# A change to a kernel

A Trainium2 kernel in Tile for eight cores. Each change is traced through the code before it is run; then its result is given, and at the end why.

## The inputs

From the reference program:

~~~python
D_MODEL = 1024
BATCH = 1
SEQ = 256
DEPTH = 4
N_MIXERS = 3
EPS = 1e-6
N_NORMS = 6
D_FF = 2816
CONV_W = 3
ATT_HEADS = 16
ATT_HD = 64
DILATION_PAIRS = ((128, 1), (512, 4), (2048, 16))
N_GROUPS = len(DILATION_PAIRS)
ATT_BLOCK = 128
ROPE_THETA = 500000.0
ROT_DIM = ATT_HD // 4
ML_HEADS = 4
ML_DQK = 128
ML_DV = D_MODEL // ML_HEADS
ML_CHUNK = 64
ML_PROJ = 2 * ML_HEADS * ML_DQK + 2 * ML_HEADS * ML_DV + 2 * ML_HEADS
N_CONV_LAYERS = (DEPTH + 2) // 3
N_ATTN_LAYERS = (DEPTH + 1) // 3
N_MLSTM_LAYERS = DEPTH // 3
kernel_name = "hybrid_conv_dilattn_mlstm_macaron"
_drawn_inputs = setup_float32
def setup_float32(seed: int = 0) -> dict:
    key = jax.random.key(0)
    ks = jax.random.split(key, 18)
    D = D_MODEL
    def w(k, shape, fan_in):
        return jax.random.normal(k, shape, jnp.float32) * fan_in ** -0.5
    return {
        "x": jax.random.normal(ks[0], (BATCH, SEQ, D), jnp.float32),
        "norm_g": 1.0 + 0.05 * jax.random.normal(ks[1], (DEPTH, N_NORMS, D), jnp.float32),
        "ffn1_wg": w(ks[2], (DEPTH, D, D_FF), D),
        "ffn1_wu": w(ks[3], (DEPTH, D, D_FF), D),
        "ffn1_wd": w(ks[4], (DEPTH, D_FF, D), D_FF),
        "ffn2_wg": w(ks[5], (DEPTH, D, D_FF), D),
        "ffn2_wu": w(ks[6], (DEPTH, D, D_FF), D),
        "ffn2_wd": w(ks[7], (DEPTH, D_FF, D), D_FF),
        "conv_w_in": w(ks[8], (N_CONV_LAYERS, D, 3 * D), D),
        "conv_k": w(ks[9], (N_CONV_LAYERS, CONV_W, D), CONV_W),
        "conv_w_out": w(ks[10], (N_CONV_LAYERS, D, D), D),
        "attn_w_in": w(ks[11], (N_ATTN_LAYERS, D, N_GROUPS * 3 * ATT_HEADS * ATT_HD), D),
        "attn_w_out": w(ks[12], (N_ATTN_LAYERS, ATT_HEADS * ATT_HD, D), ATT_HEADS * ATT_HD),
        "mlstm_w_in": w(ks[13], (N_MLSTM_LAYERS, D, ML_PROJ), D),
        "mlstm_b_i": 0.01 * jax.random.normal(ks[14], (N_MLSTM_LAYERS, ML_HEADS), jnp.float32),
        "mlstm_b_f": jnp.linspace(3.0, 6.0, ML_HEADS, dtype=jnp.float32)[None, :]
                     + 0.01 * jax.random.normal(ks[15], (N_MLSTM_LAYERS, ML_HEADS), jnp.float32),
        "mlstm_w_out": w(ks[16], (N_MLSTM_LAYERS, ML_HEADS * ML_DV, D), ML_HEADS * ML_DV),
    }
def setup_float32(seed=0):
    import zlib
    import numpy as np
    out = dict(_drawn_inputs(seed))
    spreads = {}
    factors = {'mlstm_b_i': 56.402}
    for name, (base, spread) in spreads.items():
        noise = np.random.default_rng([zlib.crc32(name.encode()), seed]).standard_normal(out[name].shape)
        drawn = base * np.exp(spread * noise) if base else spread * noise
        out[name] = __import__('jax').numpy.asarray(drawn.astype(out[name].dtype))
    for name, factor in factors.items():
        out[name] = (out[name] * factor).astype(out[name].dtype)
    return out
def setup_inputs():
    return {k: jnp.asarray(v).astype(jnp.bfloat16) for k, v in setup_float32(0).items()}
~~~

## The kernel

This version passes the check below. Parts that the changes do not touch are left out, as marked.

~~~python
import collections
import ml_dtypes
import numpy as np
import concourse.bass as bass
from concourse import mybir
BF = mybir.dt.bfloat16
F32 = mybir.dt.float32
I32 = mybir.dt.int32
ACT = mybir.ActivationFunctionType
OP = mybir.AluOpType
AX = mybir.AxisListType
GROUPS = [list(range(8))]
EPS = 1e-6
NEG = -1.0e30
# ... lines 15 to 24 left out
    w_row = (None, C8, None)
    return {
        "ffn1_wg": w_col, "ffn1_wu": w_col, "ffn1_wd": w_row,
        "ffn2_wg": w_col, "ffn2_wu": w_col, "ffn2_wd": w_row,
        "conv_k": w_col, "conv_w_out": w_row,
        "attn_w_out": w_row, "mlstm_w_out": w_row,
    }
def _tables():
    bf = ml_dtypes.bfloat16
    t = {}
# ... lines 35 to 56 stand in the diff
    nc = tc.nc
    import contextlib
    with contextlib.ExitStack() as st:
        _Kernel(tc, nc, ins, outs, st).run()
class _Buf:
    def __init__(self, k, name, shape, dt, psum=None, bufs=2, ring=None):
        self.k, self.name, self.shape, self.dt, self.psum, self.bufs = k, name, list(shape), dt, psum, bufs
        self.writers, self.readers, self.tile, self.bank = [], [], None, None
        self.prev = None
        if psum is None:
            hist = k.rings.setdefault(ring or name, [])
            if len(hist) >= bufs:
                self.prev = hist[-bufs]
            hist.append(self)
        self.ring = ring or name
    def __getitem__(self, i):
        if self.tile is None:
            if self.psum is not None:
                self.tile = self.k.ps.tile(self.shape, self.dt, tag=f"bank{self.bank}", bufs=1, name=self.name)
            else:
                self.tile = self.k.act.tile(self.shape, self.dt, tag=self.ring, bufs=self.bufs, name=self.name)
        return self.tile[i]
class _Weight:
    def __init__(self, k, shape, dt, tag, bufs, name, static=None):
        self.k, self.shape, self.dt, self.tag, self.bufs, self.name = k, shape, dt, tag, bufs, name
        self.static, self.tile, self.pieces = static, None, []
        hist = k.rings.setdefault(tag, [])
        self.prev = hist[-bufs] if len(hist) >= bufs else None
        hist.append(self)
# ... lines 86 to 92 left out
    def load(self, dst, src, dur, rank=None, **kw):
        piece = _Buf(self.k, self.name, [1], self.dt, bufs=10 ** 6, ring="pieces")
        fn = lambda e: self.k.nc.sync.dma_start(out=dst(self.get()), in_=src(), **kw)
        o = self.k.o(("DMA", dur), fn, w=[piece], kind="load")
        o.prio, o.before = rank, self.prev
        self.pieces.append(piece)
        return piece
class _Op:
    __slots__ = ("engs", "fn", "deps", "users", "cp", "start", "end", "eng", "ins", "release", "uses", "left",
                 "n", "kind", "h", "prio", "before", "dur", "bias")
class _Recorder:
    LAT = 0.15
    def __init__(self, k):
        self.k, self.ops, self.h, self.bias = k, [], 0, 0.0
    def op(self, engs, fn, r=(), w=(), parts=False, release=0.0, kind=None):
# ... lines 108 to 110 left out
        o.engs, o.fn, o.users, o.release, o.kind = dict(engs), fn, [], release, kind
        o.eng = o.ins = None
        o.h, o.bias = self.h, self.bias
# ... lines 114 to 169 left out
        after = collections.defaultdict(list)
        at = -1
# ... lines 172 to 186 left out
    def schedule(self):
# ... lines 188 to 206 left out
        while ready:
            best = None
            cands = []
            for o in ready:
                bank = 0.0
                ok = True
                for t in o.uses:
# ... lines 214 to 216 left out
                    if not f:
                        ok = False
# ... lines 219 to 243 left out
            for t in o.uses:
# ... lines 245 to 247 left out
                b = min((b for b in classes[t.psum] if b in free), key=lambda b: (bank_time[b], b))
                free.remove(b)
                t.bank = b
            for t in o.uses:
                users_left[id(t)] -= 1
                if users_left[id(t)] == 0:
                    free.add(t.bank)
                    bank_time[t.bank] = max(x.end for x in t.readers + t.writers) + 0.16
            ready.remove(o)
            order.append(o)
            for u in o.users:
                u.left -= 1
                if u.left == 0:
                    ready.append(u)
        return order
    def emit(self, order):
        pe = 1.5
        prev = None
        for o, a in order:
            if o.kind == "load":
                d = o.fn("DMA")
                if a is not None and a is not prev:
                    self.k.tc.add_manual_dep(
                        d.ins, a.ins.ins.name,
# ... lines 272 to 275 left out
            if o.eng == "PE":
# ... lines 277 to 279 left out
            o.ins = o.fn(o.eng)
def A(n):
    return 0.093 + n * 0.00083
def D(n):
    return 0.066 + n / 960
def M(n, count=1):
    return count * max(0.027, n / 1950)
class _Kernel:
    def __init__(self, tc, nc, ins, outs, st):
        self.tc, self.nc, self.ins, self.out = tc, nc, ins, outs[0]
        P = lambda name, bufs: st.enter_context(tc.tile_pool(name=name, bufs=bufs))
        self.const = P("const", 1)
        self.wpool = P("weights", 1)
        self.act = P("act", 2)
# ... lines 294 to 296 left out
        self.rec = _Recorder(self)
        self.o = self.rec.op
    def setup(self):
        nc, const, ins = self.nc, self.const, self.ins
        nc.scalar.preload_act_table_set("natural_log_exp_and_others")
        self.pid = nc.sync.partition_id()
        self.hid = self.pid // 2
        tabs = _tables()
        self.t = {}
        for name, a in tabs.items():
            h = nc.inline_tensor(a, name="tab_" + name)
            dt = F32 if a.dtype == np.float32 else BF
            self.t[name] = const.tile(list(a.shape), dt, name="c_" + name)
            setattr(self, "_late_" + name, h)
# ... lines 311 to 317 stand in the diff
        nc.scalar.dma_start(out=self.t["ident"][:], in_=self._late_ident[:])
        nc.scalar.dma_start(out=self.ng[:], in_=ins["norm_g"][:].rearrange("a b d -> (a b) d"))
        nc.scalar.dma_start(out=self.t["ones_d"][:], in_=self._late_ones_d[:])
        mem = lambda name, shape, v, dt=F32: (lambda t: (nc.gpsimd.memset(t[:], v), t)[1])(const.tile(shape, dt, name=name))
        self.ones_b = mem("ones_b", [128, 128], 1.0, BF)
        self.eps = mem("epsc", [128, 1], EPS)
        self.eps_row = mem("eps_row", [1, 16], EPS)
        self.ones_row = mem("ones_row", [1, 128], 1.0)
        self.nffn = 0
        self.wds = [self.wpool.tile([128, 3, 1024], BF, name=f"wd{i}") for i in range(3)]
        self.wmlg = self.wpool.tile([128, 8, 33], BF, name="wmlg")
        nc.gpsimd.memset(self.wmlg[:], 0.0)
        for t in self.wds:
            nc.gpsimd.memset(t[0:32, 2, :], 0.0)
        self.vx = mem("vx", [128, 2, 129], 1.0, BF)
        self.ubufs = [const.tile([128, 2 + 256], F32, name=f"ubuf{i}") for i in range(2)]
        for t in self.ubufs:
            nc.gpsimd.memset(t[:, 0:2], 0.0)
        nc.scalar.dma_start(out=self.t["sel"][:], in_=self._late_sel[:])
        self.w = [self.queue_load(i) for i in range(len(self.subs))]
# ... lines 338 to 349 stand in the diff
    def gain(self, idx, half=False):
        g = self.gh if half else self.g
        return g[:, idx, :].unsqueeze(2).to_broadcast([128, 8, 16])
    def queue_load(self, si):
        s = self.subs[si]
        if s["kind"] == "ffn":
            return self.load_ffn(s["which"], s["l"], si)
        return getattr(self, "load_" + s["kind"])(*([s["l"] // 3] if s["kind"] == "conv" else []))
    def load_ffn(self, which, l, si):
        ins = self.ins
        out = []
        for j, n in enumerate(("wg", "wu")):
            w = _Weight(self, [128, 8, 352], BF, n, 3, f"{n}{which}{l}")
            src = ins[f"ffn{which}_{n}"][l].rearrange("(k p) c -> p k c", p=128)
            p = [w.load(lambda t, i=i: t[:, 2 * i:2 * i + 2, :], lambda i=i, src=src: src[:, 2 * i:2 * i + 2, :], 0.55,
                        rank=1 + 4 * j + i if si == 0 else None) for i in range(4)]
            out.append((w, p))
        wd = _Weight(self, None, BF, "wd", 3, "wd", static=self.wds[self.nffn % 3])
        self.nffn += 1
        sd = ins[f"ffn{which}_wd"][l]
        r = (lambda i: 11 + i) if si == 0 else (lambda i: None)
        p = [wd.load(lambda t, i=i: t[:, i, :], lambda i=i: sd[128 * i:128 * i + 128, :], 0.73, rank=r(i))
             for i in range(2)]
        p.append(wd.load(lambda t: t[32:128, 2, :], lambda: sd[256:352, :], 0.6, rank=r(2)))
        out.append((wd, p))
        return out
    def load_cols(self, w, src, offs):
        return [[w.load(lambda t, q=q, k=k: t[:, k:k + 4, q, :],
                        lambda k=k, o=o: src[:, k:k + 4, bass.ds(o, 128)], 0.73) for k in (0, 4)]
                for q, o in offs]
    def load_out(self, src, name):
        wo = _Weight(self, [128, 1, 1024], BF, "wmo", 2, name)
        return wo, [wo.load(lambda t: t[:, 0, :], lambda: src, 0.73)]
    def load_conv(self, j):
        ins = self.ins
        w = _Weight(self, [128, 8, 3, 128], BF, "wconv", 1, f"wconv{j}")
        src = ins["conv_w_in"][j].rearrange("(k p) c -> p k c", p=128)
        p = self.load_cols(w, src, [(q, self.pid * 128 + 1024 * q) for q in (1, 2, 0)])
        p = {q: x for q, x in zip((1, 2, 0), p)}
        kb = _Weight(self, [128, 3], BF, "kb", 2, f"kb{j}")
        kp = kb.load(lambda t: t[:], lambda: ins["conv_k"][j].rearrange("w c -> c w"), 0.2, allow_slow_non_contiguous=True)
        return w, p, self.load_out(ins["conv_w_out"][j], f"wco{j}"), kb, kp
    def load_attn(self):
        ins = self.ins
        w = _Weight(self, [128, 8, 9, 128], BF, "wattn", 1, "wattn")
        src = ins["attn_w_in"][0].rearrange("(k p) c -> p k c", p=128)
        p = self.load_cols(w, src, [(q, self.pid * 128 + 1024 * q) for q in range(9)])
        wo = self.load_out(ins["attn_w_out"][0], "wao")
        return w, p, wo, self.late_table("rope", 0.2), self.late_table("amask", 0.6)
    def load_mlstm(self):
        ins = self.ins
        w = _Weight(self, [128, 8, 4, 128], BF, "wml", 1, "wml")
        wgt = _Weight(self, [128, 8, 33], BF, "wmlg", 1, "wmlg", static=self.wmlg)
        src = ins["mlstm_w_in"][0].rearrange("(k p) c -> p k c", p=128)
        pg = [wgt.load(lambda t, q=q: t[:, :, 32 * q:32 * q + 1],
                       lambda q=q: src[:, :, bass.ds(self.hid + 3072 + 4 * q, 1)], 0.3,
                       allow_slow_non_contiguous=True) for q in range(2)]
        offs = [self.hid * 128, self.hid * 128 + 512, self.pid * 128 + 1024, self.pid * 128 + 2048]
        p = self.load_cols(w, src, list(enumerate(offs)))
        bb = _Weight(self, [1, 2], BF, "mlbb", 1, "mlbb")
        pb = [bb.load(lambda t, i=i: t[:, i:i + 1], lambda i=i, n=n: ins[n][:, bass.ds(self.hid, 1)], 0.1)
              for i, n in enumerate(("mlstm_b_i", "mlstm_b_f"))]
        wo = self.load_out(ins["mlstm_w_out"][0], "wmlo")
        return w, p, wgt, pg, wo, bb, pb, self.late_table("lmask", 0.1)
    def buf(self, name, h, shape, dt=F32, bufs=1):
        return _Buf(self, f"{name}{h}", shape, dt, bufs=bufs)
    def big(self, name, h, dt=F32, bufs=1):
        return self.buf(name, h, [128, 8, 16], dt, bufs)
    def psum(self, name, shape, cls="m", dt=F32):
        return _Buf(self, name, shape, dt, psum=cls)
    def bk(self, r):
        return r.unsqueeze(1).to_broadcast([128, 8, 16])
    def mm(self, *a, **k):
        return self.nc.tensor.matmul(*a, **k)
# ... lines 424 to 429 left out
        return self.nc.tensor.transpose(out, in_, self.t["ident"][:n, :n])
    def copy(self, e, out, in_):
        return self.nc.scalar.copy(out, in_) if e == "ACT" else self.nc.vector.tensor_copy(out, in_)
# ... lines 433 to 436 left out
    def tt(self, out, a, b, op=OP.mult):
        return self.nc.vector.tensor_tensor(out, a, b, op)
    def ac(self, out, in_, f, **k):
        return self.nc.scalar.activation(out, in_, f, **k)
    def dst(self, tag, h):
        i = self.turn[tag, h] = self.turn.get((tag, h), -1) + 1
        tiles = getattr(self, tag)[h]
# ... lines 444 to 446 left out
    def send(self, src, ap, dst, kind, dur=0.73):
# ... lines 448 to 450 left out
        def fn(e):
            inc = self.cc.remote_dma_broadcast_einops(dst[:], ap(), remote_sem=sem, **pat)
            self.cc.wait_inc(sem, inc, acquire=[dst[:]])
        self.o(("POOL", dur), fn, r=[src], w=[dst], kind="send")
        return dst
    def sumsq(self, sq, name, eps_row=None, behind=()):
# ... lines 457 to 461 left out
        def fn(e):
            for k in range(8):
                self.mm(ss[:], lhsT=self.t["ones_d"][:], rhs=sq[:, k, :],
                        start=(k == 0 and eps_row is None), stop=(k == 7))
        self.o(("PE", 0.22), fn, r=[sq], w=[ss])
        return ss
    def rsqrt(self, ss, name, h, bias=None):
# ... lines 469 to 473 left out
    def exchange(self, h, yb, s, nxt):
        st, o = self.st[h], self.o
# ... lines 476 to 478 left out
        for c in range(2):
            def fn(e, c=c):
                for k in range(4):
                    self.mm(ysum[:, 4 * c + k, :], lhsT=recv[c][:, k * 128:(k + 1) * 128], rhs=self.t["sel"][:],
                            start=True, stop=True)
# ... lines 484 to 526 left out
        self.o(("DVE", 0.08), lambda e: self.nc.vector.tensor_scalar(ve[0:1, :], ss2[0:1, :], EPS, EPS, OP.add, OP.mult),
               r=[ss2], w=[ve])
        self.st[h]["eps_row"] = (lambda: ve[0:1, :], [ve])
    def down(self, hts, wd, h):
        wd, wp = wd
        y = [self.psum(f"y{c}", [128, 512], "y") for c in range(2)]
        n = len(hts)
        bias = self.rec.bias
# ... lines 535 to 542 left out
        for c in range(2):
# ... lines 544 to 546 left out
            out.append(yb)
        self.rec.bias = bias
# ... lines 549 to 553 left out
    def proj(self, dst, ap, lhs, xn, wp):
        for c in range(2):
            def fn(e, c=c):
                for k in range(4 * c, 4 * c + 4):
                    self.mm(ap().rearrange("p (r t) -> p r t", r=8), lhsT=lhs(k), rhs=self.xk(xn, k),
                            start=(k == 0), stop=(k == 7))
            self.o(("PE", M(128, 4)), fn, r=[xn, *wp[c * len(wp) // 2:(c + 1) * len(wp) // 2]], w=[dst])
# ... lines 561 to 563 left out
    def ffn(self, si, h):
        o, nc = self.o, self.nc
        (wg, wgp), (wu, wup), wd = self.w[si]
# ... lines 567 to 569 left out
        for m in range(3):
            m0 = m * 128 if m < 2 else 224
            pg = self.psum("pg", [128, 128])
            self.proj(pg, lambda pg=pg: pg[:], lambda k, m0=m0: wg[:, k, m0:m0 + 128], xn, wgp)
            gr = self.buf(f"gr{m}", h, [128, 128])
            sg = self.buf(f"sg{m}", h, [128, 128])
            o(("DVE", 0.2), lambda e, gr=gr, pg=pg: self.tt(gr[:], pg[:], r2v()), r=[pg, r2], w=[gr])
            o(("ACT", 0.2), lambda e, gr=gr, sg=sg: self.ac(sg[:], gr[:], ACT.Exp, scale=-1.0), r=[gr], w=[sg])
            o(("ACT", 0.2), lambda e, sg=sg: self.ac(sg[:], sg[:], ACT.Ln, bias=1.0), r=[sg], w=[sg])
            o(("ACT", 0.2), lambda e, sg=sg: self.ac(sg[:], sg[:], ACT.Exp, scale=-1.0), r=[sg], w=[sg])
            hts.append((gr, sg))
        ht = []
        for m in range(3):
            m0 = m * 128 if m < 2 else 224
            gr, sg = hts[m]
            pu = self.psum("pu", [128, 128])
            self.proj(pu, lambda pu=pu: pu[:], lambda k, m0=m0: wu[:, k, m0:m0 + 128], xn, wup)
            o(("DVE", 0.2), lambda e, gr=gr, sg=sg: self.tt(gr[:], gr[:], sg[:]), r=[gr, sg], w=[gr])
            t = self.buf(f"ht{m}", h, [128, 128], BF)
            o(("DVE", 0.2), lambda e, t=t, gr=gr, pu=pu: self.tt(t[:], gr[:], pu[:]), r=[gr, pu], w=[t])
            ht.append((t, lambda t=t: t[:]))
        return self.down(ht, wd, h)
    def conv(self, si, h):
# ... lines 593 to 596 left out
        if h == 0:
            self.kf = self.buf("kf", "", [128, 3])
            o(("DVE", 0.08), lambda e, kf=self.kf: nc.vector.tensor_copy(kf[:], kb[:]), r=[xn, kp], w=[self.kf])
            self.ub = _Buf(self, "ubuf", [1], F32, bufs=2)
            self.ub.tile = self.ubufs[0 if si == 1 else 1]
        kf, u = self.kf, self.ub
        off = 2 + 128 * h
        T = lambda n, dt=F32: self.buf(n, h, [128, 128], dt)
        rr, c, a, ht = T("rr"), T("cs"), T("cva"), T("htc", BF)
        o(("DVE", 0.2), lambda e: self.tt(rr[:], r2v(), r2v()), r=[r2], w=[rr])
        P = {}
        for q in (1, 2, 0):
# ... lines 609 to 622 stand in the diff
        wi, wp, wo, ropep, maskp = self.w[si]
        xn = self.st[h]["xn"]
        wv = lambda: wi[:].rearrange("p k q c -> p k (q c)")
        rope = self.t["rope"]
        if h == 0:
            self.kT = [self.buf(f"kT{g}", "", [128, 256], BF, bufs=1) for g in range(3)]
            self.av = [[self.buf(f"av{i}{g}", "", [128, 128], BF, bufs=1) for g in range(3)] for i in range(2)]
        kT, av = self.kT, self.av
        bc = lambda a, b: rope[:, h, a:b].unsqueeze(1).to_broadcast([128, 4, b - a])
        qT = []
        for g in range(3):
            self.rec.bias = AB[0] - AB[1] * g
            pq = self.psum("pq", [128, 384], "a")
            for c in range(4):
                def fn(e, c=c, g=g, pq=pq):
                    for k in range(2 * c, 2 * c + 2):
                        self.mm(pq[:], lhsT=self.xt(xn, k), rhs=wv()[:, k, g * 384:(g + 1) * 384],
                                start=(k == 0), stop=(k == 7))
                o(("PE", M(384, 2)), fn, r=[xn, *(wp[3 * g + i][c // 2] for i in range(3))], w=[pq])
            self.rec.bias = AB[2 + h] - 0.1 * g
            qk = self.buf(f"qk{g}", h, [128, 2, 128], BF, bufs=1)
            t1, t2 = self.buf(f"rt1{g}", h, [128, 4, 16], bufs=1), self.buf(f"rt2{g}", h, [128, 4, 16], bufs=1)
            pv = lambda pq=pq: pq[:, 0:256].rearrange("p (u d) -> p u d", u=4)
            o(("ACT", 0.27), lambda e, qk=qk, pq=pq: self.copy(e, qk[:].rearrange("p a b -> p (a b)"), pq[:, 0:256]),
              r=[pq], w=[qk])
            o(("DVE", 0.14), lambda e, t1=t1, pv=pv: self.tt(t1[:], pv()[:, :, 0:16], bc(0, 16)), r=[pq, ropep], w=[t1])
            o(("DVE", 0.1), lambda e, t2=t2, pv=pv: self.tt(t2[:, :, 0:8], pv()[:, :, 8:16], bc(16, 24)), r=[pq], w=[t2],
              parts=True)
            o(("DVE", 0.1), lambda e, t2=t2, pv=pv: self.tt(t2[:, :, 8:16], pv()[:, :, 0:8], bc(24, 32)), r=[pq], w=[t2],
              parts=True)
            o(("DVE", 0.14), lambda e, qk=qk, t1=t1, t2=t2: self.tt(
                qk[:].rearrange("p a (c d) -> p (a c) d", c=2)[:, :, 0:16], t1[:], t2[:], OP.add), r=[t1, t2], w=[qk])
            o(("ACT", 0.17), lambda e, pq=pq, g=g: self.copy(e, av[h][g][:], pq[:, 256:384]), r=[pq], w=[av[h][g]])
            tp = self.psum("tp", [128, 2, 128], "a", BF)
            def tfn(e, tp=tp, qk=qk):
                for a in range(2):
                    self.tr(tp[:, a, :], qk[:, a, :])
            o(("PE", M(128, 2)), tfn, r=[qk], w=[tp])
            q = self.buf(f"qT{g}", h, [128, 128], BF, bufs=1)
            o({"ACT": 0.17, "DVE": 0.2}, lambda e, q=q, tp=tp: self.copy(e, q[:], tp[:, 0, :]), r=[tp], w=[q])
# ... lines 663 to 727 stand in the diff
        self.rec.bias = 0.0
        return y
    def mlstm(self, si, h):
        o, nc = self.o, self.nc
        wi, wp, wgt, pgt, wo, bb, pb, lmp = self.w[si]
        xn = self.st[h]["xn"]
# ... lines 734 to 740 stand in the diff
            for b in self.vxb:
                b.tile = self.vx
        mlb, mk, vxb, rows = self.mlb, self.mk, self.vxb, self.rows
        crow, brow, mrow = rows["c"][h], rows["b"][h], rows["m"][h]
        gp = self.psum("gp", [33, 128])
        def gfn(e):
            for k in range(8):
                self.mm(gp[:], lhsT=wgt[:, k, :], rhs=self.xt(xn, k), start=(k == 0), stop=(k == 7))
        o(("PE", M(128, 8)), gfn, r=[xn, *pgt], w=[gp])
# ... lines 750 to 757 stand in the diff
        o(("DVE", 0.2), lambda e: nc.vector.scalar_tensor_tensor(lf[:], frow[:], 0.0, er[:], OP.min, OP.subtract),
          r=[frow, er], w=[lf])
        scan = nc.vector.tensor_tensor_scan
        pb, pm = rows["b"][0], rows["m"][0]
        o(("DVE", 0.33), lambda e: scan(brow[:], self.ones_row[:], lf[:], pb[:, 127:128] if h else 0.0, OP.mult, OP.add),
          r=[lf] + ([pb] if h else []), w=[brow])
# ... lines 764 to 771 stand in the diff
            for c in range(2):
                def fn(e, t=t, q=q, c=c):
                    for k in range(4 * c, 4 * c + 4):
                        self.mm(t[:], lhsT=wi[:, k, q, :], rhs=self.xt(xn, k), start=(k == 0), stop=(k == 7))
                o(("PE", M(128, 4)), fn, r=[xn, wp[q][c]], w=[t])
            pq.append(t)
        qT = F("mqT", [128, 128], BF)
        o({"ACT": 0.17, "DVE": 0.2}, lambda e: self.copy(e, qT[:], pq[0][:]), r=[pq[0]], w=[qT])
        o({"ACT": 0.17, "DVE": 0.2}, lambda e: self.copy(e, mk[h][:], pq[1][:]), r=[pq[1]], w=[mk[h]])
        pvo = self.psum("pvo", [128, 256])
        wv = lambda: wi[:].rearrange("p k q c -> p k (q c)")
        for c in range(4):
            def fn(e, c=c):
                for k in range(2 * c, 2 * c + 2):
                    self.mm(pvo[:], lhsT=self.xt(xn, k), rhs=wv()[:, k, 256:512], start=(k == 0), stop=(k == 7))
            o(("PE", M(256, 2)), fn, r=[xn, wp[2][c // 2], wp[3][c // 2]], w=[pvo])
        o({"ACT": 0.17, "DVE": 0.2}, lambda e: self.copy(e, self.vx[:, h, 0:128], pvo[:, 0:128]), r=[pvo], w=[vxb[h]])
        og = F("og", [128, 128])
        o(("ACT", 0.17), lambda e: self.ac(og[:], pvo[:, 128:256], ACT.Exp, scale=-1.0), r=[pvo], w=[og])
        o(("ACT", 0.2), lambda e: self.ac(og[:], og[:], ACT.Ln, bias=1.0), r=[og], w=[og])
        o(("ACT", 0.2), lambda e: self.ac(og[:], og[:], ACT.Exp, scale=-1.0), r=[og], w=[og])
# ... lines 793 to 799 stand in the diff
        o(("PE", 0.28), lambda e: self.mm(ep[:, 0:128], lhsT=self.ones_row[:], rhs=negM[:], start=True, stop=True),
          r=[negM], w=[ep], parts=True)
        o(("PE", 0.1), lambda e: self.mm(ep[:, 130:131], lhsT=negm[:], rhs=one, start=True, stop=True),
          r=[negm], w=[ep], parts=True)
        sp = self.psum("msp", [128, 2, 128])
        for s in range(ns):
            o(("PE", M(128)), lambda e, s=s: self.mm(sp[:, s, :], lhsT=mk[s][:], rhs=qT[:], start=True, stop=True),
              r=[mk[s], qT], w=[sp], parts=True)
        cc, wt, em = F("ccol", [128, 4]), F("wt", [128, 2, 128]), F("em", [128, 1])
# ... lines 809 to 814 left out
        o(("DVE", 0.27), lambda e: nc.vector.scalar_tensor_tensor(
            wt[:, h, :], ep[:, 0:128], cc[:, h:h + 1], self.t["lmask"][:], OP.add, OP.add), r=[ep, cc, lmp], w=[wt])
        o(("ACT", 0.2), lambda e: self.ac(wt[:, h, :], wt[:, h, :], ACT.Exp), r=[wt], w=[wt])
        if h == 1:
            o(("ACT", 0.25), lambda e: self.ac(wt[:, 0, :], ep[:, 0:128], ACT.Exp, bias=cc[:, 0:1]), r=[ep, cc], w=[wt],
              parts=True)
        o(("ACT", 0.09), lambda e: self.ac(em[:], cc[:, 2:3], ACT.Exp), r=[cc], w=[em])
        aT = F("aT", [128, 2, 128], BF)
        o(("DVE", D(128 * ns)), lambda e: nc.vector.scalar_tensor_tensor(
            aT[:, :ns, :], sp[:, :ns, :], 128.0 ** -0.5, wt[:, :ns, :], OP.mult, OP.mult), r=[sp, wt], w=[aT])
        num = self.psum("num", [128, 129], "a")
        def nfn(e):
            for s in range(ns):
                self.mm(num[:], lhsT=aT[:, s, :], rhs=self.vx[:, s, :], start=(s == 0), stop=(s == ns - 1))
        o(("PE", M(129, ns)), nfn, r=[aT] + vxb[:ns], w=[num])
        dn, hv = F("dn", [128, 2]), F("hv", [128, 128], BF)
        o(("ACT", 0.06), lambda e: self.ac(dn[:, 0:1], num[:, 128:129], ACT.Abs), r=[num], w=[dn])
        o(("DVE", 0.08), lambda e: self.tt(dn[:, 0:1], dn[:, 0:1], em[:], OP.max), r=[dn, em], w=[dn])
        o(("DVE", 0.08), lambda e: nc.vector.reciprocal(dn[:, 1:2], dn[:, 0:1]), r=[dn], w=[dn])
        o(("DVE", 0.27), lambda e: nc.vector.scalar_tensor_tensor(
            hv[:], num[:, 0:128], dn[:, 1:2], og[:], OP.mult, OP.mult), r=[num, dn, og], w=[hv])
        tp = self.psum("mtp", [128, 128], "a", BF)
        o(("PE", M(128)), lambda e: self.tr(tp[:], hv[:]), r=[hv], w=[tp])
        ht = self.buf("htm", h, [128, 128], BF)
        o({"ACT": 0.17, "DVE": 0.15}, lambda e: self.copy(e, ht[:], tp[:]), r=[tp], w=[ht])
        return self.down([(ht, lambda: ht[:])], wo, h)
    def gains(self):
        o, nc = self.o, self.nc
        gp = self.psum("gps", [128, 8, 24], "s", BF)
        def fn(e):
            for k in range(8):
                self.tr(gp[:, k, :], self.ng[:, k * 128:(k + 1) * 128], 24)
        o(("PE", 0.3), fn, w=[gp], release=2.7)
        self.gb = _Buf(self, "gainsb", [1], F32, bufs=1)
        self.ggb = _Buf(self, "ggb", [1], F32, bufs=1)
        o(("DVE", 0.26), lambda e: nc.vector.tensor_copy(self.g[:].rearrange("p n k -> p k n"), gp[:]), r=[gp], w=[self.gb])
        o(("DVE", 0.2), lambda e: nc.vector.tensor_scalar(self.gh[:], self.g[:], 0.5, None, OP.mult), r=[self.gb],
          w=[self.ggb])
        def ggfn(e):
            for a, b in zip(self.subs, self.subs[1:]):
                src = self.gh if a["half"] else self.g
                i = self.tt(self.gg[:, b["idx"], :], src[:, a["gpost"], :], self.g[:, b["gpre"], :])
            return i
        o(("DVE", 0.88), ggfn, r=[self.ggb], w=[self.ggb], release=8.0)
    def head(self, h):
        o, nc, st = self.o, self.nc, self.st[h]
        xn = self.buf("xn0", h, [128, 8, 128], BF, bufs=1)
        sq = self.buf("sq0", h, [128, 8, 128], BF, bufs=1)
        for j in range(2):
            xt = self.psum("xt0", [128, 4, 128], "y", BF)
            def fn(e, xt=xt, j=j):
                for k in range(4):
                    self.tr(xt[:, k, :], self.xtok[h][:, (4 * j + k) * 128:(4 * j + k + 1) * 128])
            o(("PE", 0.27), fn, r=[self.xtokp[h]], w=[xt])
            for k in range(4):
                kk = 4 * j + k
                o(("DVE", 0.2), lambda e, xt=xt, k=k, kk=kk: nc.vector.tensor_scalar(
                    xn[:, :, kk * 16:(kk + 1) * 16], xt[:, k, :].rearrange("p (r t) -> p r t", r=8),
                    self.g[:, 0, kk:kk + 1], None, OP.mult), r=[xt, self.gb], w=[xn], parts=True)
            o(("ACT", 0.52), lambda e, xt=xt, j=j: self.ac(sq[:, 4 * j:4 * j + 4, :], xt[:], ACT.Square), r=[xt], w=[sq],
              parts=True)
        ss = self.psum("ss0", [128, 128], "s")
        def sfn(e):
            for k in range(8):
                self.mm(ss[:], lhsT=self.t["ones_d"][:], rhs=sq[:, k, :], start=(k == 0), stop=(k == 7))
        o(("PE", M(128, 8)), sfn, r=[sq], w=[ss])
        r2 = self.buf("r20", h, [128, 8, 16], bufs=1)
        r2f = lambda: r2[:].rearrange("p r t -> p (r t)")
        o(("ACT", 0.2), lambda e: self.ac(r2f(), ss[:], ACT.Ln, bias=self.eps[:]), r=[ss], w=[r2])
        o(("ACT", 0.2), lambda e: self.ac(r2f(), r2f(), ACT.Exp, scale=-0.5), r=[r2], w=[r2])
        st["xn"], st["r2"] = xn, r2
        xp = self.psum("xp", [128, 8, 16], "s", BF)
# ... lines 887 to 889 left out
        o(("PE", 0.22), xfn, r=[self.xinp[h]], w=[xp])
        st["x"] = x = self.big("x", h, bufs=3)
        o(("DVE", 0.2), lambda e: nc.vector.tensor_copy(x[:], xp[:]), r=[xp], w=[x])
# ... lines 893 to 896 left out
    def store(self, x, h):
        o = self.o
        xb = self.big("xfin", h, BF)
        o({"ACT": 0.2, "DVE": 0.14}, lambda e: self.copy(e, xb[:], x[:]), r=[x], w=[xb])
        op = self.psum("op", [16, 1024], "a", BF)
        def fn(e):
            for k in range(8):
                self.tr(op[:, k * 128:(k + 1) * 128], xb[:, k, :])
        o(("PE", 0.55), fn, r=[xb], w=[op])
        ob = self.buf("ob", h, [16, 1024], BF)
        for c in range(2):
            o({"ACT": 0.48, "DVE": 0.35}, lambda e, c=c: self.copy(e, ob[:, c * 512:(c + 1) * 512],
# ... lines 909 to 915 stand in the diff
        subs = self.subs = []
        for l in range(4):
            for kind, which, g in (("ffn", 1, 0), (("conv", "attn", "mlstm", "conv")[l], 0, 2), ("ffn", 2, 4)):
                subs.append(dict(kind=kind, which=which, l=l, gpre=l * 6 + g, gpost=l * 6 + g + 1,
                                 half=kind == "ffn", defer=kind in ("ffn", "conv"), idx=len(subs)))
        self.st = [{}, {}]
        self.turn = {}
        self.nsem = 0
        two = lambda name, shape, dt: [[const.tile(shape, dt, name=f"{name}{h}{i}") for i in range(2)] for h in range(2)]
# ... lines 925 to 929 left out
        outs = [t[:] for group in (self.recv, self.xnx, self.r2x) for pair in group for t in pair]
        E = mybir.EngineType
        with tc.manual_schedule(engines={E.PE, E.Activation, E.DVE, E.Pool, E.SP}):
            with tc.collective(replica_groups=GROUPS, shared_outs=outs, sems=NSEMS) as cc:
# ... lines 934 to 939 left out
                for si, s in enumerate(subs):
# ... lines 941 to 946 left out
~~~

## The check

Each version is built for the chip and then run in the instruction-level simulator with its race detector on. The run must end, and the outputs must be finite and agree with the reference within bounds. A version can fail by a data race, a semaphore race, a deadlock, NaN or inf, wrong values, a read of memory that it has not written, or a refusal by the build. The simulator fills memory that was never written with NaN and refuses most reads of bytes that still belong to an earlier tile. Tile gives a tile its slot at its first write; tiles of one tag take their slots in the order in which the code first writes them, while other ready work may be reordered; a deadlock over slots is found when the kernel is built. The race detector takes semaphore waits and drains, with what follows from them, as order. Queue order serves between TensorE's matmuls and transposes, except in the row-tile case below; on another engine it does not order a compute instruction's write after an earlier compute instruction's read, whatever the distance. It also counts as data races, when nothing orders them, two engines on one PSUM bank and 32-partition quadrant, reads included; two matmuls from different row tiles of one tiling mode into one bank and quadrant; and two Pool instructions in which different Q7 cores both read or both write the same 16 partitions, the cores being counted from each operand's start partition. A wait on an engine's compute instruction covers its earlier compute instructions. Most reads of SBUF or PSUM bytes last written under another tensor's name are refused, padding included.

## Change 1, to the kernel above

~~~diff
--- before.py
+++ after.py
@@ -35,22 +35,24 @@
     t["ident"] = np.eye(128, dtype=np.float32).astype(bf)
     t["sel"] = np.tile(np.eye(16, dtype=np.float32), (8, 1)).astype(bf)
     t["ones_d"] = np.full((128, 128), 1.0 / 1024, np.float32).astype(bf)
+    perm = np.arange(128).reshape(32, 4).T.reshape(-1)
     pos = np.arange(256, dtype=np.float32)
     inv = np.float32(500000.0) ** (-np.arange(0, 16, 2, dtype=np.float32) / np.float32(16))
     ang = (pos[:, None] * inv[None, :].astype(np.float32)).astype(np.float32)
     c, s = np.cos(ang).astype(np.float32), np.sin(ang).astype(np.float32)
     rope = np.concatenate([c, c, -s, s], axis=1)
-    t["rope"] = np.ascontiguousarray(rope.reshape(2, 128, 32).transpose(1, 0, 2))
-    i = np.arange(256)[:, None]
-    j = np.arange(256)[None, :]
-    rel = i - j
-    g0 = (rel >= 0) & (rel <= 128)
-    g1 = (rel >= 0) & (rel % 4 == 0)
-    g2 = (rel >= 0) & (rel % 16 == 0)
-    m = [np.where(g, 0.0, NEG).astype(np.float32) for g in (g0, g1, g2)]
-    t["amask"] = np.concatenate([x[128:, :] for x in m], axis=1).astype(bf)
-    s_ = np.arange(128)[:, None]
-    t_ = np.arange(128)[None, :]
+    t["rope"] = np.ascontiguousarray(rope.reshape(2, 128, 32)[:, perm].transpose(1, 0, 2))
+    mask = lambda ok: np.where(ok, 0.0, NEG).astype(np.float32)
+    cols = []
+    for h in range(2):
+        i = (128 * h + perm)[:, None]
+        keys = np.concatenate([128 * k + perm for k in range(h + 1)])[None, :]
+        cols.append(mask((i - keys >= 0) & (i - keys <= 128)))
+        own = np.concatenate([128 * k + perm.reshape(4, 32)[np.arange(128) // 32] for k in range(h + 1)], axis=1)
+        for dil in (4, 16):
+            cols.append(mask((i - own >= 0) & ((i - own) % dil == 0)))
+    t["amask"] = np.concatenate(cols, axis=1).astype(bf)
+    s_, t_ = perm[:, None], perm[None, :]
     t["lmask"] = np.where(s_ <= t_, 0.0, NEG).astype(np.float32).astype(bf)
     return t
 def kernel(tc, ins, outs):
@@ -311,7 +313,7 @@
         self.xtok, self.xtokp = [], []
         for h in range(2):
             x = _Weight(self, [128, 1024], BF, f"xtok{h}", 1, f"xtok{h}", static=const.tile([128, 1024], BF, name=f"xtok{h}"))
-            self.xtokp.append(x.load(lambda t: t[:], lambda h=h: ins["x"][0, 128 * h:128 * h + 128, :], 0.73,
+            self.xtokp.append(x.load(lambda t: t[:], lambda h=h: self.rows_of(ins["x"], h), 0.73,
                                      rank=(0, 10)[h]))
             self.xtok.append(x)
         self.ng = const.tile([24, 1024], BF, name="ng")
@@ -338,12 +340,19 @@
         self.xin, self.xinp = [], []
         for h in range(2):
             xi = _Weight(self, [16, 1024], BF, f"xin{h}", 1, f"xin{h}", static=const.tile([16, 1024], BF, name=f"xin{h}"))
-            self.xinp.append(xi.load(lambda t: t[:], lambda h=h: ins["x"][0, bass.ds(self.pid * 16 + 128 * h, 16), :],
+            self.xinp.append(xi.load(lambda t: t[:], lambda h=h: self.rows_of(ins["x"], h)[
+                bass.ds(self.hid, 1), bass.ds((self.pid % 2) * 16, 16)].squeeze(0),
                                      0.2, rank=20 + h))
             self.xin.append(xi)
         self.g = const.tile([128, 24, 8], F32, name="gains")
         self.gh = const.tile([128, 24, 8], F32, name="gains_half")
         self.gg = const.tile([128, 12, 8], F32, name="gg")
+    def rows_of(self, x, h):
+        return x[0, 128 * h:128 * h + 128, :].rearrange("(j c) d -> c j d", c=4)
+    def nat(self, ap):
+        return ap.rearrange("p (c j) -> p j c", c=4)
+    def seq(self, ap):
+        return ap.rearrange("p (j c) -> p j c", c=4)
     def late_table(self, n, dur):
         w = _Weight(self, None, None, n, 1, n, static=self.t[n])
         return w.load(lambda t: t[:], lambda: getattr(self, "_late_" + n)[:], dur)
@@ -609,14 +618,14 @@
             P[q] = self.psum(f"cv{q}", [128, 128])
             self.proj(P[q], lambda p=P[q]: p[:], lambda k, q=q: wi[:, k, q, :], xn, wp[q])
         o(("DVE", 0.2), lambda e: self.tt(c[:], P[1][:], rr[:]), r=[P[1], rr], w=[c])
-        o(("DVE", 0.2), lambda e: self.tt(u[:, off:off + 128], P[2][:], c[:]), r=[P[2], c], w=[u], parts=True)
+        o(("DVE", 0.2), lambda e: self.tt(self.seq(u[:, off:off + 128]), self.nat(P[2][:]), self.nat(c[:])), r=[P[2], c], w=[u], parts=True)
         o({"ACT": 0.2, "DVE": 0.2},
           lambda e: (self.ac(a[:], u[:, off:off + 128], ACT.Copy, scale=kf[:, 0:1]) if e == "ACT" else
                      nc.vector.tensor_scalar(a[:], u[:, off:off + 128], kf[:, 0:1], None, OP.mult)), r=[u, kf], w=[a])
         for j in (1, 2):
             o(("DVE", 0.27), lambda e, j=j: nc.vector.scalar_tensor_tensor(
                 a[:], u[:, off - j:off - j + 128], kf[:, j:j + 1], a[:], OP.mult, OP.add), r=[u, a, kf], w=[a])
-        o(("DVE", 0.2), lambda e: self.tt(ht[:], a[:], P[0][:]), r=[a, P[0]], w=[ht])
+        o(("DVE", 0.2), lambda e: self.tt(self.nat(ht[:]), self.seq(a[:]), self.nat(P[0][:])), r=[a, P[0]], w=[ht])
         return self.down([(ht, lambda: ht[:])], wo, h)
     def attn(self, si, h):
         o, nc = self.o, self.nc
@@ -663,65 +672,68 @@
             o({"ACT": 0.17, "DVE": 0.2}, lambda e, tp=tp, g=g: self.copy(e, kT[g][:, h * 128:(h + 1) * 128], tp[:, 1, :]),
               r=[tp], w=[kT[g]], parts=True)
             qT.append(q)
-        nk = 128 * (h + 1)
-        W, nb = 3 * nk, 3 * (h + 1)
-        pieces = [(0, 3)] if h == 0 else [(0, 2), (2, 3)]
-        np_ = len(pieces)
-        mask = self.t["amask"][:].rearrange("p (g b c) -> p g b c", g=3, b=2)
+        nt = h + 1
+        n0, W = 128 * nt, 192 * nt
+        moff = 0 if h == 0 else 192
+        mask = self.t["amask"]
         pT = []
         for hh in range(2):
             b0 = hh * 64
-            mx = self.buf(f"mx{hh}", h, [128, 4], bufs=1)
-            den = self.buf(f"den{hh}", h, [128, 4], bufs=1)
-            p = self.buf(f"p{hh}", h, [128, 768], BF, bufs=1)
-            sps = []
-            for pi, (ga, gb) in enumerate(pieces):
-                sp = self.psum("sp", [128, 512], "m")
-                wd = (gb - ga) * nk
-                o(("PE", M(wd)), lambda e, sp=sp, ga=ga, gb=gb, wd=wd: self.mm(
-                    sp[:, :wd].rearrange("p (g c) -> p g c", c=nk), lhsT=self.t["ident"][:],
-                    rhs=mask[:, ga:gb, 1, :] if h == 0 else mask[:, ga:gb].rearrange("p g b c -> p g (b c)"),
-                    start=True, stop=False), r=[*kT, *qT, maskp], w=[sp])
-                for g in range(ga, gb):
-                    o(("PE", M(nk)), lambda e, sp=sp, g=g, ga=ga, gb=gb, b0=b0: self.mm(
-                        sp[:, (g - ga) * nk:(g - ga + 1) * nk], lhsT=qT[g][b0:b0 + 64, :],
-                        rhs=kT[g][b0:b0 + 64, 0:nk], start=False, stop=(g == gb - 1)), r=[qT[g], kT[g]], w=[sp])
-                o(("DVE", D(wd)), lambda e, sp=sp, pi=pi, wd=wd, mx=mx: nc.vector.tensor_reduce(
-                    mx[:, pi:pi + 1], sp[:, :wd], AX.X, OP.max), r=[sp], w=[mx], parts=True)
-                sps.append(sp)
-            if np_ == 2:
-                o(("DVE", 0.12), lambda e, mx=mx: nc.vector.tensor_scalar(
-                    mx[:, 3:4], mx[:, 0:1], mx[:, 1:2], -0.125, OP.max, OP.mult), r=[mx], w=[mx])
-            else:
-                o(("DVE", 0.08), lambda e, mx=mx: nc.vector.tensor_scalar(
-                    mx[:, 3:4], mx[:, 0:1], -0.125, None, OP.mult), r=[mx], w=[mx])
-            for pi, (ga, gb) in enumerate(pieces):
-                o(("ACT", 0.13 + A((gb - ga) * nk)), lambda e, p=p, sp=sps[pi], mx=mx, den=den, ga=ga, gb=gb, pi=pi: self.ac(
-                    p[:, ga * nk:gb * nk], sp[:, :(gb - ga) * nk], ACT.Exp, bias=mx[:, 3:4], scale=0.125,
-                    accum_out=den[:, pi:pi + 1]), r=[sps[pi], mx], w=[p, den], parts=True)
-            if np_ == 2:
-                o(("DVE", 0.08), lambda e, den=den: self.tt(den[:, 0:1], den[:, 0:1], den[:, 1:2], OP.add), r=[den], w=[den])
-            o(("DVE", 0.08), lambda e, den=den: nc.vector.reciprocal(den[:, 3:4], den[:, 0:1]), r=[den], w=[den])
+            mx = self.buf(f"mx{hh}", h, [128, 2], bufs=1)
+            den = self.buf(f"den{hh}", h, [128, 2], bufs=1)
+            p = self.buf(f"p{hh}", h, [128, 384], BF, bufs=1)
+            sp = self.psum("sp", [128, 384], "m")
+            o(("PE", M(W)), lambda e, sp=sp: self.mm(
+                sp[:, :W], lhsT=self.t["ident"][:], rhs=mask[:, moff:moff + W], start=True, stop=False),
+                r=[*kT, *qT, maskp], w=[sp])
+            for g in (1, 2):
+                def fn(e, sp=sp, b0=b0, g=g):
+                    o0 = n0 + (g - 1) * 32 * nt
+                    keys = kT[g][b0:b0 + 64, :].rearrange("p (h c j) -> p h c j", h=2, c=4)
+                    for c in range(4):
+                        self.mm(sp[32 * c:32 * c + 32, o0:o0 + 32 * nt].rearrange("p (h j) -> p h j", h=nt),
+                                lhsT=qT[g][b0:b0 + 64, 32 * c:32 * c + 32], rhs=keys[:, :nt, c, :],
+                                start=False, stop=False)
+                o(("PE", M(32 * nt, 4)), fn, r=[qT[g], kT[g]], w=[sp])
+            o(("PE", M(n0)), lambda e, sp=sp, b0=b0: self.mm(
+                sp[:, :n0], lhsT=qT[0][b0:b0 + 64, :], rhs=kT[0][b0:b0 + 64, 0:n0], start=False, stop=True),
+                r=[qT[0], kT[0]], w=[sp])
+            o(("DVE", D(W)), lambda e, sp=sp, mx=mx: nc.vector.tensor_reduce(
+                mx[:, 0:1], sp[:, :W], AX.X, OP.max), r=[sp], w=[mx])
+            o(("DVE", 0.08), lambda e, mx=mx: nc.vector.tensor_scalar(
+                mx[:, 1:2], mx[:, 0:1], -0.125, None, OP.mult), r=[mx], w=[mx])
+            o(("ACT", 0.13 + A(W)), lambda e, p=p, sp=sp, mx=mx, den=den: self.ac(
+                p[:, :W], sp[:, :W], ACT.Exp, bias=mx[:, 1:2], scale=0.125, accum_out=den[:, 0:1]),
+                r=[sp, mx], w=[p, den])
+            o(("DVE", 0.08), lambda e, den=den: nc.vector.reciprocal(den[:, 1:2], den[:, 0:1]), r=[den], w=[den])
             o(("DVE", 0.1 + W / 3000), lambda e, p=p, den=den: nc.vector.tensor_scalar(
-                p[:, :W], p[:, :W], den[:, 3:4], None, OP.mult), r=[p, den], w=[p])
-            pt = self.psum("pt", [128, 6, 128], "a", BF)
+                p[:, :W], p[:, :W], den[:, 1:2], None, OP.mult), r=[p, den], w=[p])
+            pt = self.psum("pt", [128, 2, 128], "a", BF)
             def tfn(e, pt=pt, p=p):
-                for b in range(nb):
+                for b in range(nt):
                     self.tr(pt[:, b, :], p[:, b * 128:(b + 1) * 128])
-            o(("PE", M(128, nb) * 1.5), tfn, r=[p], w=[pt])
-            t = self.buf(f"pT{hh}", h, [128, 6, 128], BF, bufs=1)
-            o({"ACT": A(128 * nb), "DVE": D(128 * nb) * 0.7}, lambda e, t=t, pt=pt: self.copy(e, t[:, :nb, :], pt[:, :nb, :]),
+            o(("PE", M(128, nt) * 1.2), tfn, r=[p], w=[pt])
+            t = self.buf(f"pT{hh}", h, [128, 2, 128], BF, bufs=1)
+            t2 = self.buf(f"pD{hh}", h, [128, 128], BF, bufs=1)
+            o({"ACT": A(n0), "DVE": D(n0) * 0.7}, lambda e, t=t, pt=pt: self.copy(e, t[:, :nt, :], pt[:, :nt, :]),
               r=[pt], w=[t])
-            pT.append(t)
+            o(("DVE", D(64 * nt)), lambda e, t2=t2, p=p: nc.vector.transpose(t2[:, :64 * nt], p[:, n0:W]), r=[p], w=[t2])
+            pT.append((t, t2))
         oT = self.psum("oT", [128, 128], "a")
         for hh in range(2):
             def fn(e, hh=hh):
                 b0 = hh * 64
-                for b in range(nb):
-                    g, kt = b // (h + 1), b % (h + 1)
-                    self.mm(oT[b0:b0 + 64, :], lhsT=av[kt][g][:, b0:b0 + 64], rhs=pT[hh][:, b, :],
-                            start=(b == 0), stop=(b == nb - 1))
-            o(("PE", M(128, nb)), fn, r=[pT[hh]] + [v for i in range(h + 1) for v in av[i]], w=[oT], parts=True)
+                t, t2 = pT[hh]
+                for kt in range(nt):
+                    self.mm(oT[b0:b0 + 64, :], lhsT=av[kt][0][:, b0:b0 + 64], rhs=t[:, kt, :], start=(kt == 0), stop=False)
+                for g in (1, 2):
+                    for kt in range(nt):
+                        for c in range(4):
+                            r0, f0 = 32 * c, 32 * ((g - 1) * nt + kt)
+                            self.mm(oT[b0:b0 + 64, r0:r0 + 32], lhsT=av[kt][g][r0:r0 + 32, b0:b0 + 64],
+                                    rhs=t2[r0:r0 + 32, f0:f0 + 32], start=False, stop=(g == 2 and kt == nt - 1 and c == 3),
+                                    tile_position=(r0, b0))
+            o(("PE", M(128, nt) + 0.03 * 8 * nt), fn, r=[*pT[hh]] + [v for i in range(h + 1) for v in av[i]], w=[oT], parts=True)
         ht = self.buf("hta", h, [128, 128], BF)
         o({"ACT": 0.17, "DVE": 0.2}, lambda e: self.copy(e, ht[:], oT[:]), r=[oT], w=[ht])
         y = self.down([(ht, lambda: ht[:])], wo, h)
@@ -734,7 +746,7 @@
         F = lambda n, shape, dt=F32: self.buf(n, h, shape, dt, bufs=1)
         if h == 0:
             self.mk = [self.buf(f"mkT{i}", "", [128, 128], BF, bufs=1) for i in range(2)]
-            self.rows = {n: [self.buf(f"{n}{i}", "", [1, 128], bufs=1) for i in range(2)] for n in ("c", "b", "m")}
+            self.rows = {n: [self.buf(f"{n}{i}", "", [1, 128], bufs=1) for i in range(2)] for n in ("c", "b", "m", "p")}
             self.mlb = self.buf("mlb", "", [1, 2], bufs=1)
             o(("DVE", 0.07), lambda e: nc.vector.tensor_copy(self.mlb[:], bb[:]), r=[xn, *pb], w=[self.mlb])
             self.vxb = [_Buf(self, f"vx{i}", [1], BF, bufs=1) for i in range(2)]
@@ -750,8 +762,8 @@
         irow, frow, er, lf = (F(n, [1, 128]) for n in ("irow", "frow", "erow", "lf"))
         negM, negm = F("negM", [1, 128]), F("negm", [1, 128])
         ts = nc.vector.tensor_scalar
-        o(("DVE", 0.25), lambda e: ts(frow[:], gp[32:33, :], mlb[:, 1:2], None, OP.add), r=[gp, mlb], w=[frow])
-        o(("DVE", 0.25), lambda e: ts(irow[:], gp[0:1, :], mlb[:, 0:1], None, OP.add), r=[gp, mlb], w=[irow])
+        o(("DVE", 0.25), lambda e: ts(self.seq(frow[:]), self.nat(gp[32:33, :]), mlb[:, 1:2], None, OP.add), r=[gp, mlb], w=[frow])
+        o(("DVE", 0.25), lambda e: ts(self.seq(irow[:]), self.nat(gp[0:1, :]), mlb[:, 0:1], None, OP.add), r=[gp, mlb], w=[irow])
         o(("ACT", 0.2), lambda e: self.ac(er[:], frow[:], ACT.Abs), r=[frow], w=[er])
         o(("ACT", 0.2), lambda e: self.ac(er[:], er[:], ACT.Exp, scale=-1.0), r=[er], w=[er])
         o(("ACT", 0.2), lambda e: self.ac(er[:], er[:], ACT.Ln, bias=1.0), r=[er], w=[er])
@@ -764,8 +776,11 @@
         o(("DVE", 0.2), lambda e: self.tt(crow[:], irow[:], brow[:], OP.subtract), r=[irow, brow], w=[crow])
         o(("DVE", 0.33), lambda e: scan(mrow[:], crow[:], crow[:], pm[:, 127:128] if h else 0.0, OP.max, OP.max),
           r=[crow] + ([pm] if h else []), w=[mrow])
-        o(("DVE", 0.13), lambda e: ts(negM[:], mrow[:], -1.0, None, OP.mult), r=[mrow], w=[negM])
-        o(("DVE", 0.2), lambda e: self.tt(negm[:], negM[:], brow[:], OP.subtract), r=[negM, brow], w=[negm])
+        o(("DVE", 0.13), lambda e: ts(self.nat(negM[:]), self.seq(mrow[:]), -1.0, None, OP.mult), r=[mrow], w=[negM])
+        o(("DVE", 0.2), lambda e: self.tt(
+            self.nat(negm[:]), self.nat(negM[:]), self.seq(brow[:]), OP.subtract), r=[negM, brow], w=[negm])
+        cpos = rows["p"][h]
+        o({"ACT": 0.2, "DVE": 0.13}, lambda e: self.copy(e, self.nat(cpos[:]), self.seq(crow[:])), r=[crow], w=[cpos])
         pq = []
         for q in range(2):
             t = self.psum(f"pqk{q}", [128, 128])
@@ -793,7 +808,7 @@
         ns = h + 1
         ep = self.psum("ep", [128, 132])
         one = self.ones_row[:, 0:1]
-        crows = rows["c"][:ns]
+        crows = rows["p"][:ns]
         for s in range(ns):
             o(("PE", 0.1), lambda e, s=s: self.mm(ep[:, 128 + s:129 + s], lhsT=crows[s][:], rhs=one, start=True, stop=True),
               r=[crows[s]], w=[ep], parts=True)
@@ -909,7 +924,7 @@
                                                                   op[:, c * 512:(c + 1) * 512]),
               r=[op], w=[ob], parts=True)
         full = self.send(ob, lambda: ob[:], self.dst("recv2", h), "R p f -> S (R p) f")
-        o(("POOL", 0.01), lambda e: self.nc.sync.dma_start(out=self.out[0, h * 128:(h + 1) * 128, :], in_=full[:]),
+        o(("POOL", 0.01), lambda e: self.nc.sync.dma_start(out=self.rows_of(self.out, h), in_=full[:]),
           r=[full])
     def run(self):
         nc, tc, const = self.nc, self.tc, self.const
~~~

### Trace

1. Hunks in order.
 - `_tables`: adds `perm`; reorders `rope`; `amask` becomes a list of six column blocks; `lmask` is permuted.
 - `setup`: `xtok` loads go through `rows_of`.
 - `xin` loads take a dynamic class and half; helpers `rows_of`, `nat`, `seq` are added.
 - `conv`: the write of `u` and the final product use `nat`/`seq`.
 - `attn`: one `sp` tile [128, 384] per head half, 32-row class matmuls into `sp`, `pt` of two blocks, a DVE transpose into `pD`, and 32-row matmuls with `tile_position=(r0, b0)` into `oT`.
 - `mlstm`: row ring "p", permuted `frow`, `irow`, `negM`, `negm`, and a copy `cpos`.
 - `crows` reads "p"; the final store goes through `rows_of`.

2. Permutation. `np.arange(128).reshape(32, 4).T.reshape(-1)` gives perm[32c+j] = 4j+c: perm[0]=0, perm[1]=4, perm[32]=1, perm[127]=127. `rows_of` with `"(j c) d -> c j d", c=4` puts row 4j+c at position 32c+j, the same map. For `xin`, core 5 has `hid`=2 and half 1, so class 2, j 16..31, which is positions 80..95 = 16·5..16·5+15. Core 0 gets 0..15 and core 7 gets class 3, j 16..31, positions 112..127. This matches the former 16-row shares. The output uses the same view, so the order is undone at the store. How the builder treats a [4, 32, 1024] source against a [128, 1024] tile is not in the printed lines; the element order and count agree.

3. Mask columns. For h=0: 128 + 32 + 32 = 192. For h=1: 256 + 64 + 64 = 384. Total 576. The code uses `moff = 0 if h == 0 else 192` and `W = 192 * nt`, so slices 0:192 and 192:576. Does dropping other classes lose keys? Groups 1 and 2 need rel divisible by 4 or 16, so query and key share their residue mod 4, which is their class; 128 is a multiple of 4. Only own-class keys can be unmasked, and `own` lists these, tile k first and then j. No key is lost.

4. Class scores. `keys` views `kT` as (h, c, j) and takes `keys[:, :nt, c, :]`, shape [64, nt, 32]. Output is `sp[32*c:32*c+32, o0:o0+32*nt]`, with o0 = 128 or 160 for h=0 and 256 or 320 for h=1. The last column is 384, 1536 bytes in fp32, inside one bank. Operands: K=64 from b0, M=32, output starts 0, 32, 64, 96. The Trainium skill's TensorE page allows column positions 0/32/64/96. Do these collide? For one `sp`, c changes only the column tile; the row tile stays b0. Different column tiles may use the same bank, and here they also write different quadrants. The other head half has another `sp`. The mask matmul is K=128, a different tiling mode, and it opens with `start=True` over all W columns on 128 partitions; later ones accumulate with `start=False`. Suspicion closed for `sp`.

5. Softmax. `mx[:, 0:1]` is written by the reduce, `mx[:, 1:2]` by the scale; `den[:, 0:1]` by `accum_out`, `den[:, 1:2]` by the reciprocal. Each column is written before it is read, and all 0:W columns of `p` are written by the Exp.

6. Transposes. PE transposes blocks 0..nt-1 of `p`, the group-0 keys, into `pt`; the copy reads `pt[:, :nt, :]` only. The DVE transposes `p[:, n0:W]`, [128, 64·nt] in bf16. The VectorE transpose works in 32×32 blocks, and 64 or 128 columns divide by 32. Block f on partitions 32c..32c+31 becomes key j on partitions and query j on columns. f = (g-1)·nt + kt matches f0 and the column order of step 3. Both operands are in SBUF at partition 0.

7. PV products, values. `av[kt][g][r0:r0+32, b0:b0+64]` are keys of class c and `t2[r0:r0+32, f0:f0+32]` their weights. The output `oT[b0:b0+64, r0:r0+32]` holds queries of class c. The first group-0 matmul covers all 128 columns with `start=True`, so the later 32-column products add onto set bits. The arithmetic is right.

8. PV products, placement. For hh=0, h=0, g=1, kt=0 the loop `for c in range(4)` issues:
 - c=0: position (0, 0), output `oT[0:64, 0:32]`;
 - c=1: position (32, 0), output `oT[0:64, 32:64]`;
 - c=2: position (64, 0), output `oT[0:64, 64:96]`;
 - c=3: position (96, 0), output `oT[0:64, 96:128]`.
 All have K=32 and M=64, one tiling mode, with four different row tiles. `oT` is [128, 128] fp32, 512 bytes per partition, one bank. All four therefore write quadrants 0 and 1 of the same bank. Does disjointness of columns save it? The PSUM page of the Trainium skill says that two TensorE writes from different row tiles of one mode into one bank and quadrant collide: error 1004 at four or more fp32 columns per matmul. Here there are 32 columns.

9. Is there an order between them? All are issued inside one `fn`, back to back, with nothing between that waits. The recorder sees a single PE op with `w=[oT]`, so it puts no edge inside. TensorE queue order is not enough across row tiles of one mode in one bank and quadrant, and Tile gives these TensorE instructions queue order only; nothing here supplies separate PSUM tiles or synchronization. The next loop trips behave alike: h=1, g=2, kt=1 ends with c=2 at (64, b0) and c=3 at (96, b0). For hh=1 the quadrants are 2 and 3, with the same conflict within themselves. hh=0 against hh=1 is harmless, since their quadrants differ. The finding stands: unordered row-tile writes into one bank and quadrant, on every schedule.

10. Does the removed code have this? It used `lhsT=av[kt][g][:, b0:b0 + 64]`, K=128, one full row tile, so the conflict is new.

11. Conv. `self.seq(u[:, off:off + 128])` receives `nat` operands: sequence element 4j+c takes position 32c+j. The taps `off - j` then run on sequence order, and off=130 for h=1 still finds the previous columns 128 and 129. `ht` is written in `nat` order from `seq(a)` and `nat(P[0])`. The DVE product has one PSUM input in each case, `P[2]` or `P[0]`. Closed.

12. mLSTM. `frow` and `irow` are put in sequence order before the scans, whose carry reads column 127, the last in time. `negM`, `negm` and `cpos` return to position order, matching qT, mk, vx and the permuted `lmask`. `negm` uses `nat(negM)` and `seq(brow)`, consistent. `rows["p"]` holds two buffers with `bufs=1` each, and `cpos` for h=0 is written whole before h=1 reads it through `r=[crows[s]]`. Closed.

13. Weighing. Order, masks, conv and mLSTM all close. Legality of `tile_position` shapes and of the DMA view shape in the builder is unseen, and row position 96 is listed as allowed. The one certain fault is the first c=0 and c=1 pair in layer 1's attention writing `oT` from row tiles 0 and 32. It does not depend on scheduling, and the race detector should report a PSUM conflict before any output is compared.

Verdict before the run: it fails with a data race (chance of passing: 7 in 100).

### Result

The version failed with a data race.

~~~text
concourse.bass_interp.WorkerRaceCondition: Worker process crashed during simulation: 1 (exit code 1), 2 (exit code 1), 3 (exit code 1), 4 (exit code 1), 5 (exit code 1), 6 (exit code 1), 7 (exit code 1), 8 (exit code 1)
Worker 1 raised bass_rust.PsumBankConflict: PSUM bank conflict (core 0): PE WRITE(oT_1791) and the earlier PE WRITE(oT_1791) both use PSUM bank 3, partitions 0-31, and nothing orders them: the earlier instruction is PE instruction #1592 and engine PE is only synchronized with PE instructions through #1582. PSUM collision: two Tensor Engine matmuls from different row tiles (stationary operands at SBUF partitions 0 and 32, tiling mode 32x64) write the same PSUM bank quadrant (partitions 0-63 and 0-63) without ordering. The PE array runs different row tiles of one tiling mode concurrently; on trn [cut]
Prior Instruction I-1793 :  PE Matmult out=[dt.float32@oT_1791_set:[[128, 64], [1, 32]]] in=[dt.bfloat16@pD00_1777_set:[[128, 32], [1, 32]], dt.bfloat16@av01_1672_set:[[128, 32], [1, 64]]] start_tensor_calc=False stop_tensor_calc=False tile_size=(32, 64) tile_position=(0, 0) ldweights=False  layer=timed_kernel
Current Instruction I-1794 :  PE Matmult out=[dt.float32@oT_1791_set+32:[[128, 64], [1, 32]]] in=[dt.bfloat16@pD00_1777_set+4096:[[128, 32], [1, 32]], dt.bfloat16@av01_1672_set+4096:[[128, 32], [1, 64]]] start_tensor_calc=False stop_tensor_calc=False tile_size=(32, 64) tile_position=(32, 0) ldweights=False  layer=timed_kernel
Prior Instruction Traceback:
File "kernel.py", line 62, in kernel
_Kernel(tc, nc, ins, outs, st).run()
File "kernel.py", line 961, in run
self.rec.emit(self.rec.plan())
File "kernel.py", line 282, in emit
o.ins = o.fn(o.eng)
File "kernel.py", line 733, in fn
self
~~~

## Trying a fix

Steps 8 and 9 found it: I-1793 is the c=0 product at tile_position (0, 0), I-1794 c=1 at (32, 0), both writing `oT_1791`, bank 3. PE instruction #1592 lies past the synchronized #1582. A repair can remove the differing row tiles, order them or supply separate PSUM tiles.

~~~diff
--- before.py
+++ after.py
@@ -719,20 +719,26 @@
               r=[pt], w=[t])
             o(("DVE", D(64 * nt)), lambda e, t2=t2, p=p: nc.vector.transpose(t2[:, :64 * nt], p[:, n0:W]), r=[p], w=[t2])
-            pT.append((t, t2))
+            bd = self.buf(f"pB{hh}", h, [128, 2 * nt, 128], BF, bufs=1)
+            def bfn(e, bd=bd, t2=t2):
+                nc.vector.memset(bd[:], 0.0)
+                for c in range(4):
+                    r0 = 32 * c
+                    i = nc.vector.tensor_copy(bd[r0:r0 + 32, :, r0:r0 + 32],
+                                              t2[r0:r0 + 32, :64 * nt].rearrange("p (f j) -> p f j", j=32))
+                return i
+            o(("DVE", D(256 * nt) + 4 * D(64 * nt)), bfn, r=[t2], w=[bd])
+            pT.append((t, bd))
         oT = self.psum("oT", [128, 128], "a")
         for hh in range(2):
             def fn(e, hh=hh):
                 b0 = hh * 64
-                t, t2 = pT[hh]
+                t, bd = pT[hh]
                 for kt in range(nt):
                     self.mm(oT[b0:b0 + 64, :], lhsT=av[kt][0][:, b0:b0 + 64], rhs=t[:, kt, :], start=(kt == 0), stop=False)
                 for g in (1, 2):
                     for kt in range(nt):
-                        for c in range(4):
-                            r0, f0 = 32 * c, 32 * ((g - 1) * nt + kt)
-                            self.mm(oT[b0:b0 + 64, r0:r0 + 32], lhsT=av[kt][g][r0:r0 + 32, b0:b0 + 64],
-                                    rhs=t2[r0:r0 + 32, f0:f0 + 32], start=False, stop=(g == 2 and kt == nt - 1 and c == 3),
-                                    tile_position=(r0, b0))
-            o(("PE", M(128, nt) + 0.03 * 8 * nt), fn, r=[*pT[hh]] + [v for i in range(h + 1) for v in av[i]], w=[oT], parts=True)
+                        self.mm(oT[b0:b0 + 64, :], lhsT=av[kt][g][:, b0:b0 + 64],
+                                rhs=bd[:, (g - 1) * nt + kt, :], start=False, stop=(g == 2 and kt == nt - 1))
+            o(("PE", M(128, 3 * nt)), fn, r=[*pT[hh]] + [v for i in range(h + 1) for v in av[i]], w=[oT], parts=True)
         ht = self.buf("hta", h, [128, 128], BF)
         o({"ACT": 0.17, "DVE": 0.2}, lambda e: self.copy(e, ht[:], oT[:]), r=[oT], w=[ht])
~~~

Every product into `oT` now has K=128 and one row tile, and the zeros outside the diagonal blocks keep the classes apart. The four `pB` tiles take 512 or 1024 bytes per partition, 3072 in all, less than the change freed in `p` and `pT`. Risk lies in later code that the first fault kept from running, such as the permuted mLSTM rows and the final store. Chance of passing: 80 in 100.

The patched version passed the check.

The run confirms that the check passes with every product into `oT` at K=128, and that the later code the forecast feared holds too; the patched version was not run on a chip. The patch cures the fault. It gives up the 32-partition products with `v`, returning to 3·nt matmuls per head half, and adds a memset and four copies for each half. The class scores, narrower softmax and DVE transpose stay. No other printed place needs mending.

## Why change 1 failed

The deciding rule, in the message and in the Trainium skill's PSUM page, is that different row tiles of one tiling mode may not write one bank and quadrant at once. Queue order does not cover it, and disjoint columns do not help. Before the change, K=128 in every product kept the PV loop to one row tile.

A chip would be harmed: the same page records the collision as measured, with error 1004 at four or more fp32 columns; each class product here has 32.

The trace in hindsight. The verdict before the run was right, and steps 8 and 9 decided it. Step 8's counts hold: four row tiles, 32 columns, quadrants 0 and 1 for `b0` = 0. Step 10 holds too: the old loop used `av[kt][g][:, b0:b0 + 64]`, K=128. Step 2 leaves the shape of the [4, 32, 1024] load open, step 13 the legality of `tile_position`; the failing version was built and simulated as far as `oT`, which settles that neither is refused by the build. The failing run stopped in layer 1's attention, so no outputs were compared and the mLSTM of layer 2 was not reached. The patched version leaves the conv and mLSTM lines unchanged, so its passing run bears out steps 11 and 12; it also keeps the masks and class scores of steps 3 and 4.

To carry over. When a matmul is split into products on partition slices of the contraction, check that different row tiles of one tiling mode never write the same PSUM bank and quadrant without a wait, even at disjoint columns.
